# A change to a kernel

A Trainium2 kernel in Tile. Each change is traced through the code before it is run; then its result is given, and at the end why.

## The reference

~~~python
import jax, jax.numpy as jnp
from jax import lax
import numpy as np
D_MODEL = 1024
BATCH = 1
SEQ = 2048
DEPTH = 2
CHUNK = 64
MIX_WIDTH = D_MODEL
ATT_HEADS = 8
ATT_HEAD_DIM = 64
ATT_WIDTH = ATT_HEADS * ATT_HEAD_DIM
LEFT_CHUNKS = 8
BAND = (LEFT_CHUNKS + 1) * CHUNK
REL_CLIP = 256
RET_HEADS = 4
RET_HEAD_DIM = 128
RET_WIDTH = RET_HEADS * RET_HEAD_DIM
SPLIT_WIDTHS = (ATT_WIDTH, ATT_WIDTH, ATT_WIDTH, ATT_WIDTH,
                RET_WIDTH, RET_WIDTH, RET_WIDTH, RET_WIDTH)
IN_WIDTH = sum(SPLIT_WIDTHS)
EPS = 1e-6
ROPE_BASE = 10000.0
NEG_INF = -1e30
kernel_name = "hybrid_chunked_attn_retention"
def rms_norm(x, gain=None):
    xf = x.astype(jnp.float32)
    y = xf * lax.rsqrt(jnp.mean(xf * xf, axis=-1, keepdims=True) + EPS)
    if gain is not None:
        y = y * gain.astype(jnp.float32)
    return y.astype(x.dtype)
def rotary_tables(positions, dim):
    inv_freq = 1.0 / (ROPE_BASE ** jnp.linspace(0.0, 1.0, dim // 2, dtype=jnp.float32))
    ang = positions.astype(jnp.float32)[:, None] * inv_freq[None, :]
    return jnp.cos(ang), jnp.sin(ang)
def apply_rotary(t, cos, sin):
    t1, t2 = jnp.split(t, 2, axis=-1)
    c = cos[None, :, None, :]
    s = sin[None, :, None, :]
    return jnp.concatenate([t1 * c - t2 * s, t1 * s + t2 * c], axis=-1)
def chunked_rel_attention(q, k, v, rel_bias):
    b, s, h, dh = q.shape
    nc = s // CHUNK
    qc = q.astype(jnp.float32).reshape(b, nc, CHUNK, h, dh)
    pad = ((0, 0), (LEFT_CHUNKS * CHUNK, 0), (0, 0), (0, 0))
    kp = jnp.pad(k.astype(jnp.float32), pad).reshape(b, nc + LEFT_CHUNKS, CHUNK, h, dh)
    vp = jnp.pad(v.astype(jnp.float32), pad).reshape(b, nc + LEFT_CHUNKS, CHUNK, h, dh)
    kb = jnp.concatenate([kp[:, j:j + nc] for j in range(LEFT_CHUNKS + 1)], axis=2)
    vb = jnp.concatenate([vp[:, j:j + nc] for j in range(LEFT_CHUNKS + 1)], axis=2)
    scores = jnp.einsum("bnqhd,bnkhd->bnhqk", qc, kb) * (dh ** -0.5)
    q_off = jnp.arange(CHUNK)[:, None] + LEFT_CHUNKS * CHUNK
    k_off = jnp.arange(BAND)[None, :]
    dist = q_off - k_off
    bias = rel_bias.astype(jnp.float32)[:, jnp.clip(dist, -REL_CLIP, REL_CLIP) + REL_CLIP]
    key_pos = (jnp.arange(nc)[:, None] - LEFT_CHUNKS) * CHUNK + k_off
    valid = (key_pos >= 0)[None, :, None, None, :]
    scores = jnp.where(valid, scores + bias[None, None], NEG_INF)
    p = jax.nn.softmax(scores, axis=-1)
    out = jnp.einsum("bnhqk,bnkhd->bnqhd", p, vb)
    return out.reshape(b, s, h * dh)
def chunkwise_retention(q, k, v, cos, sin):
    b, s, h, dk = q.shape
    dv = v.shape[-1]
    nc = s // CHUNK
    q = apply_rotary(q.astype(jnp.float32), cos, sin)
    k = apply_rotary(k.astype(jnp.float32), cos, sin) * (dk ** -0.5)
    v = v.astype(jnp.float32)
    log_g = jnp.log1p(-jnp.exp2(-5.0 - jnp.arange(h, dtype=jnp.float32)))
    idx = jnp.arange(CHUNK, dtype=jnp.float32)
    intra_decay = jnp.exp(jnp.abs(idx[:, None] - idx[None, :])[None] * log_g[:, None, None])
    k_decay = jnp.exp((CHUNK - 1 - idx)[None, :] * log_g[:, None])
    q_decay = jnp.exp((idx + 1.0)[None, :] * log_g[:, None])
    chunk_decay = jnp.exp(CHUNK * log_g)
    qc = q.reshape(b, nc, CHUNK, h, dk)
    kc = k.reshape(b, nc, CHUNK, h, dk)
    vc = v.reshape(b, nc, CHUNK, h, dv)
    att = jnp.einsum("bnihd,bnjhd->bnhij", qc, kc) * intra_decay[None, None]
    o_intra = jnp.einsum("bnhij,bnjhe->bnihe", att, vc)
    kv = jnp.einsum("bnjhd,hj,bnjhe->bnhde", kc, k_decay, vc)
    def step(state, kv_n):
        return state * chunk_decay[None, :, None, None] + kv_n, state
    _, states = lax.scan(step, jnp.zeros((b, h, dk, dv), jnp.float32), jnp.moveaxis(kv, 1, 0))
    states = jnp.moveaxis(states, 0, 1)
    o_inter = jnp.einsum("bnihd,hi,bnhde->bnihe", qc, q_decay, states)
    o = rms_norm(o_intra + o_inter)
    return o.reshape(b, s, h * dv)
def hybrid_layer(x, norm_gain, w_in, w_out, rel_bias, cos, sin):
    b, s, _ = x.shape
    hn = rms_norm(x, norm_gain)
    proj = hn @ w_in.astype(hn.dtype)
    cuts = list(np.cumsum(SPLIT_WIDTHS)[:-1])
    aq, ak, av, ag, rq, rk, rv, rg = jnp.split(proj, cuts, axis=-1)
    ya = chunked_rel_attention(aq.reshape(b, s, ATT_HEADS, ATT_HEAD_DIM),
                               ak.reshape(b, s, ATT_HEADS, ATT_HEAD_DIM),
                               av.reshape(b, s, ATT_HEADS, ATT_HEAD_DIM), rel_bias)
    yr = chunkwise_retention(rq.reshape(b, s, RET_HEADS, RET_HEAD_DIM),
                             rk.reshape(b, s, RET_HEADS, RET_HEAD_DIM),
                             rv.reshape(b, s, RET_HEADS, RET_HEAD_DIM), cos, sin)
    y = jnp.concatenate([ya * jax.nn.silu(ag.astype(jnp.float32)),
                         yr * jax.nn.silu(rg.astype(jnp.float32))], axis=-1).astype(x.dtype)
    return x + y @ w_out.astype(x.dtype)
def setup_inputs(seed: int = 0) -> dict:
    key = jax.random.key(seed)
    kx, kg, ki, ko, kb, kf = jax.random.split(key, 6)
    x = jax.random.normal(kx, (BATCH, SEQ, D_MODEL), jnp.float32)
    positions = jnp.arange(SEQ, dtype=jnp.int32)
    norm_gain = 1.0 + 0.02 * jax.random.normal(kg, (DEPTH, D_MODEL), jnp.float32)
    w_in = jax.random.normal(ki, (DEPTH, D_MODEL, IN_WIDTH), jnp.float32) * D_MODEL ** -0.5
    w_out = jax.random.normal(ko, (DEPTH, MIX_WIDTH, D_MODEL), jnp.float32) * MIX_WIDTH ** -0.5
    rel_bias = 0.1 * jax.random.normal(kb, (DEPTH, ATT_HEADS, 2 * REL_CLIP + 1), jnp.float32)
    final_gain = 1.0 + 0.02 * jax.random.normal(kf, (D_MODEL,), jnp.float32)
    return {"x": x, "positions": positions, "norm_gain": norm_gain, "w_in": w_in,
            "w_out": w_out, "rel_bias": rel_bias, "final_gain": final_gain}
def reference(x, positions, norm_gain, w_in, w_out, rel_bias, final_gain):
    cos, sin = rotary_tables(positions, RET_HEAD_DIM)
    for layer in range(DEPTH):
        x = hybrid_layer(x, norm_gain[layer], w_in[layer], w_out[layer], rel_bias[layer], cos, sin)
    return rms_norm(x, final_gain)
_drawn_inputs = setup_inputs
def setup_inputs(seed=0):
    import zlib
    import numpy as np
    out = dict(_drawn_inputs(seed))
    spreads = {}
    factors = {'rel_bias': 8.0, 'final_gain': 2.703}
    for name, (base, spread) in spreads.items():
        noise = np.random.default_rng([zlib.crc32(name.encode()), seed]).standard_normal(out[name].shape)
        drawn = base * np.exp(spread * noise) if base else spread * noise
        out[name] = __import__('jax').numpy.asarray(drawn.astype(out[name].dtype))
    for name, factor in factors.items():
        out[name] = (out[name] * factor).astype(out[name].dtype)
    return out
~~~

## The kernel

This version passes the check below. Parts that the changes do not touch are left out, as marked.

~~~python
from contextlib import ExitStack
import concourse.bass as bass
import concourse.tile as tile
from concourse import mybir
from concourse.masks import make_identity
from concourse._compat import with_exitstack
F16 = mybir.dt.float16
BF16 = mybir.dt.bfloat16
F32 = mybir.dt.float32
I32 = mybir.dt.int32
AF = mybir.ActivationFunctionType
ALU = mybir.AluOpType
AX = mybir.AxisListType
PSUM = bass.MemoryType.PSUM
DRAM = bass.MemoryType.DRAM
P = 128
EPS = 1e-6
SQRT_HALF_PI = 1.5707963267948966
RELW = 767
NEG = -1e20
LN_PSC = 10 * 0.6931471805599453
@with_exitstack
def hybrid_trunk(ctx: ExitStack, tc: tile.TileContext, x, pos, gain, gcol, w_in, w_out, rel, fgain,
                 invf, dmask, dcol, out):
    nc = tc.nc
    SEQ, D = x.shape
    DEPTH = w_in.shape[0]
    KT = D // P
    NT = SEQ // P
    NS = SEQ // 512
    NSW = 4
    act, dve, pool, pe, sp = nc.scalar, nc.vector, nc.gpsimd, nc.tensor, nc.sync
    cp = ctx.enter_context(tc.tile_pool(name="cp", bufs=1))
    b1 = ctx.enter_context(tc.tile_pool(name="b1", bufs=1))
    b2 = ctx.enter_context(tc.tile_pool(name="b2", bufs=2))
    b3 = ctx.enter_context(tc.tile_pool(name="b3", bufs=3))
    hp = ctx.enter_context(tc.tile_pool(name="hp", bufs=NS))
    w4 = ctx.enter_context(tc.tile_pool(name="w4", bufs=5))
    gp = ctx.enter_context(tc.tile_pool(name="gp", bufs=5))
    dp = ctx.enter_context(tc.tile_pool(name="dp", bufs=1, space=DRAM))
    psD = ctx.enter_context(tc.tile_pool(name="psD", bufs=2, space=PSUM))
    psS = ctx.enter_context(tc.tile_pool(name="psS", bufs=1, space=PSUM))
    psR = ctx.enter_context(tc.tile_pool(name="psR", bufs=4, space=PSUM))
    warm = cp.tile([P, 1], F32, tag="warm", name="warm")
    pool.memset(warm, 0.0)
    act.activation(warm, warm, AF.Exp)
    ones = cp.tile([P, 1], BF16, tag="ones", name="ones")
    pool.memset(ones, 1.0)
    ident = cp.tile([P, P], F32, tag="ident", name="ident")
    make_identity(nc, ident)
    nident = cp.tile([P, P], BF16, tag="nident", name="nident")
    pool.tensor_scalar(nident, ident, -1.0, None, op0=ALU.mult)
    lnsc = cp.tile([P, 1], F32, tag="lnsc", name="lnsc")
    pool.memset(lnsc, LN_PSC)
    mhalf = cp.tile([P, 1], F32, tag="mhalf", name="mhalf")
    pool.memset(mhalf, -0.5)
    invf_sb = cp.tile([P, 1], F32, tag="invf", name="invf_sb")
    gsb = cp.tile([P, DEPTH * KT], F32, tag="gsb", name="gsb")
    msk = cp.tile([P, 4, P], F32, tag="msk", name="msk")
    dcs = cp.tile([P, 12], F32, tag="dcs", name="dcs")
    y_d = [dp.tile([P, D], F32, tag=f"y_d{t}", name=f"y_d{t}") for t in range(NT)]
    x_d = [dp.tile([P, D], F32, tag=f"x_d{t}", name=f"x_d{t}") for t in range(NT)]
    tab_d = [dp.tile([2, P, 512], F32, tag=f"tab{n}", name=f"tab{n}") for n in range(NS)]
    TWO_PI = 6.283185307179586
    P1 = TWO_PI * 4096.0
    PA, PB, PC, PD = 25600.0, 134.0, 1.921875, 84.0 / 16384.0
    PE_ = P1 - PA - PB - PC - PD
    QA = 6.28125
    QB = round((TWO_PI - QA) * 2.0 ** 21) / 2.0 ** 21
    QC = TWO_PI - QA - QB
    MAGIC = 12582912.0
    PI_CL = 3.14159250259399414
    def tables(ns, wks):
        for n, wk in zip(ns, wks):
            ang, k, r, k2 = (wk[:, i, :] for i in range(4))
            pi = k2.bitcast(I32)
            for hf in range(2):
                o = n * 512 + hf * 256
                sp.dma_start(pi[hf * 64:(hf + 1) * 64, :], pos[None, o:o + 256].to_broadcast([64, 256]))
            def mulsub(dst, kk, c):
                dve.scalar_tensor_tensor(out=dst, in0=kk, scalar=-c, in1=dst, op0=ALU.mult, op1=ALU.add)
            def rnd(dst, src, mul):
                dve.tensor_scalar(dst, src, mul, MAGIC, op0=ALU.mult, op1=ALU.add)
                dve.tensor_scalar(dst, dst, -MAGIC, None, op0=ALU.add)
            dve.tensor_copy(ang, pi)
            dve.tensor_scalar(ang, ang, invf_sb[:, 0:1], None, op0=ALU.mult)
            rnd(k, ang, 1.0 / P1)
            for c in (PA, PB, PC):
                mulsub(ang, k, c)
            yield
            dve.tensor_scalar(k2, k, -(PD + PE_), None, op0=ALU.mult)
            dve.tensor_tensor(k2, k2, ang, op=ALU.add)
            rnd(k2, k2, 1.0 / TWO_PI)
            mulsub(ang, k2, QA)
            mulsub(ang, k, PD)
            yield
            mulsub(ang, k2, QB)
            mulsub(ang, k, PE_)
            mulsub(ang, k2, QC)
            yield
            dve.tensor_scalar(ang, ang, PI_CL, -PI_CL, op0=ALU.min, op1=ALU.max)
            dve.tensor_scalar(k, ang, SQRT_HALF_PI, -TWO_PI, op0=ALU.is_gt, op1=ALU.mult)
            dve.tensor_tensor(k, k, ang, op=ALU.add)
            dve.tensor_scalar(k, k, SQRT_HALF_PI, PI_CL, op0=ALU.add, op1=ALU.min)
            yield
        for wk in wks:
            ang, k, r, k2 = (wk[:, i, :] for i in range(4))
            act.activation(r, ang, AF.Sin)
            act.activation(k2, k, AF.Sin)
            dve.tensor_scalar(ang, r, -1.0, None, op0=ALU.mult)
        yield
        for n, wk in zip(ns, wks):
            ang, k, r, k2 = (wk[:, i, :] for i in range(4))
            for hf in range(2):
                sl = slice(hf * 64, hf * 64 + 64)
                cs = slice(hf * 256, hf * 256 + 256)
                sp.dma_start(tab_d[n][0, 0:64, cs], k2[sl, :])
                sp.dma_start(tab_d[n][0, 64:128, cs], k2[sl, :])
                sp.dma_start(tab_d[n][1, 0:64, cs], ang[sl, :])
                sp.dma_start(tab_d[n][1, 64:128, cs], r[sl, :])
            yield
    class St:
        pass
    def pow2_scale(mx, lo, nm):
        e = b2.tile([P, 1], I32, tag="p2e", name=f"e{nm}")
        s = b2.tile([P, 1], I32, tag="p2s", name=f"s{nm}", bufs=8)
        i = b2.tile([P, 1], I32, tag="p2i", name=f"i{nm}", bufs=24)
        dve.tensor_scalar(mx, mx, lo, None, op0=ALU.max)
        dve.tensor_scalar(e, mx.bitcast(I32), 0x7F800000, None, op0=ALU.bitwise_and)
        dve.tensor_scalar(i, e, float(14 << 23), None, op0=ALU.subtract)
        dve.tensor_scalar(s, e, -1.0, float(268 << 23), op0=ALU.mult, op1=ALU.add)
        return s.bitcast(F32), i.bitcast(F32)
    def norm_scale(sq, nm, ig=None, k=14):
        e = b2.tile([P, 1], I32, tag="p2e", name=f"e{nm}")
        s = b2.tile([P, 1], I32, tag="p2s", name=f"s{nm}", bufs=8)
        i = b2.tile([P, 1], I32, tag="p2i", name=f"i{nm}", bufs=24)
        dve.tensor_scalar(e, sq.bitcast(I32), 24, 23, op0=ALU.logical_shift_right, op1=ALU.logical_shift_left)
        dve.tensor_scalar(s, e, -1.0, float((190 + k) << 23), op0=ALU.mult, op1=ALU.add)
        dve.tensor_scalar(i, e, float((64 - k) << 23), None, op0=ALU.add)
        if ig is not None:
            dve.tensor_tensor(i.bitcast(F32), i.bitcast(F32), ig, op=ALU.mult)
        return s.bitcast(F32), i.bitcast(F32)
    gains = {}
    def gain_load(l):
        g = gains[l]
        g.b = cp.tile([P, D], F32, tag="gb", name=f"gb{l}")
        sp.dma_start(g.b, gain[l:l + 1, :].to_broadcast([P, D]))
    def gain_scale(l):
        g = gains[l] = St()
        m = b2.tile([P, KT], F32, tag="gsq", name=f"gsq{l}")
        ss = b2.tile([P, 1], F32, tag="gss", name=f"gss{l}")
        gk = gsb[:, l * KT:(l + 1) * KT]
        dve.tensor_tensor_reduce(out=m, in0=gk, in1=gk, scale=1.0, scalar=0.0, op0=ALU.mult, op1=ALU.add, accum_out=ss)
        s_, i_ = norm_scale(allsum(lowp(ss, f"g{l}"), f"g{l}"), f"g{l}", None, -1)
        g.i = b2.tile([P, 1], F32, tag="gi", name=f"gi{l}")
        g.m = b2.tile([P, 1], F32, tag="gm", name=f"gm{l}")
        g.e = b2.tile([P, 1], F32, tag="ge", name=f"ge{l}")
        dve.tensor_copy(g.i, i_)
        dve.scalar_tensor_tensor(out=g.m, in0=g.i, scalar=2.0 ** -20 / D, in1=g.i, op0=ALU.mult, op1=ALU.mult)
        dve.scalar_tensor_tensor(out=g.e, in0=g.i, scalar=2.0 ** -20 * EPS, in1=g.i, op0=ALU.mult, op1=ALU.mult)
    def mul_cols(tag, a, b, c, nm, bufs=4):
        t_ = b2.tile([P, 1], F32, tag=tag, name=f"{tag}{nm}", bufs=bufs)
        if b is None:
            pool.tensor_scalar(t_, a, c, None, op0=ALU.mult)
        else:
            pool.tensor_scalar(t_, a, c, None, op0=ALU.mult)
            pool.tensor_tensor(t_, t_, b, op=ALU.mult)
        return t_
    hT = {}
    ring = {}
    def rms(xt, m, e, nm, junk, on_dve=False):
        ss = b2.tile([P, 1], F32, tag="ss", name=f"ss{nm}")
        if on_dve:
            dve.tensor_tensor_reduce(out=junk, in0=xt, in1=xt, scale=1.0, scalar=0.0, op0=ALU.mult, op1=ALU.add,
                                     accum_out=ss)
        else:
            act.activation(junk, xt, AF.Square, accum_out=ss)
        dve.tensor_scalar(ss, ss, m, e, op0=ALU.mult, op1=ALU.add)
        rs = b2.tile([P, 1], F32, tag="rs", name=f"rs{nm}")
        pool.tensor_tensor(rs, ss, mhalf, op=ALU.pow)
        return rs
    def norm(l, t, xt, sq_dve=False, mul_dve=False):
        n, a = divmod(t, 4)
        if a == 0:
            hT[l, n] = (hp.tile([P, KT, 512], F16, tag="hTh", name=f"hTh{l}_{n}"),
                        hp.tile([P, KT, 512], F16, tag="hTl", name=f"hTl{l}_{n}"))
        hh, hl = (h_[:, :, a * P:(a + 1) * P] for h_ in hT[l, n])
        nm = f"n{l}_{t}"
        rs = rms(xt if sq_dve else xt.rearrange("p (k c) -> p k c", c=P), gains[l].m, gains[l].e, nm,
                 psS.tile([P, D], F32, tag="S", name=f"pj{nm}") if sq_dve else hh, sq_dve)
# ... lines 191 to 193 left out
        else:
            act.activation(xt, xt, AF.Copy, scale=rs[:, 0:1])
            yield
            pool.tensor_tensor(xt, xt, gains[l].b, op=ALU.mult)
        yield
        transpose_split(xt, hh, hl, nm)
        yield
    def transpose_split(src, dh, dl, nm):
        for h in range(2):
            k0, k1 = h * KT // 2, (h + 1) * KT // 2
            pt = psR.tile([P, KT // 2, P], F32, tag="small", name=f"pt{nm}_{h}")
            for kt in range(k0, k1):
                pe.transpose(pt[:, kt - k0, :], src[:, kt * P:(kt + 1) * P], ident)
            act.activation(dh[:, k0:k1, :], pt, AF.Copy)
            dve.tensor_tensor(dl[:, k0:k1, :], pt, dh[:, k0:k1, :], op=ALU.subtract)
    TSEC = (0, 1, 4, 5)
    VSEC = (2, 6, 3, 7)
    def load_sec(src, nm, halves=False):
        v = src.rearrange("(k p) c -> p k c", p=P)
        if not halves:
            st = w4.tile([P, KT, P], F32, tag="w4", name=f"st{nm}")
            sp.dma_start(st, v)
            return [(st, 0, KT)]
        h = KT // 2
        st = [b2.tile([P, h, P], F32, tag=("rot2", "rot3")[i], name=f"st{nm}_{i}") for i in range(2)]
        for i in range(2):
            sp.dma_start(st[i], v[:, i * h:(i + 1) * h, :])
        return [(st[i], i * h, (i + 1) * h) for i in range(2)]
    def pin(ins):
        if ring.get("pin"):
            tc.keep_in_program_order(ins)
    def sumsq(sts, nm, dst):
        m1 = b2.tile([P, len(sts)], F32, tag="m1", name=f"m1{nm}", bufs=4)
        for i, (st, k0, k1) in enumerate(sts):
            pin(act.activation(st if dst is None else dst[:, k0:k1, :], st, AF.Square, accum_out=m1[:, i:i + 1]))
        if len(sts) == 2:
            dve.tensor_tensor(m1[:, 0:1], m1[:, 0:1], m1[:, 1:2], op=ALU.add)
        return m1[:, 0:1]
    def lowp(m1, nm):
        mb = b2.tile([P, 1], BF16, tag="mb", name=f"mb{nm}", bufs=4)
        dve.tensor_copy(mb, m1)
        return mb
    def allsum(mb, nm):
        ps = psR.tile([P, 512], F32, tag="small", name=f"ms{nm}")
        pe.matmul(ps[:, 0:1], ones.to_broadcast([P, P]), mb, start=True, stop=True)
        m2 = b2.tile([P, 1], F32, tag="m2", name=f"m2{nm}")
        dve.tensor_scalar(m2, ps[:, 0:1], 2.0 ** -60, None, op0=ALU.max)
        return m2
    def convert(sts, dh, dl, s_):
        for (st, k0, k1) in sts:
            pin(act.activation(dh[:, k0:k1, :], st, AF.Copy, scale=s_[:, 0:1]))
        yield
        for (st, k0, k1) in sts:
            pin(dve.scalar_tensor_tensor(out=dl[:, k0:k1, :], in0=st, scalar=s_[:, 0:1], in1=dh[:, k0:k1, :],
                                         op0=ALU.mult, op1=ALU.subtract))
        yield
    class Grp:
        tdone = 0
        vdone = 0
    class Sections:
        def __init__(self, l, s, g, halves=False):
            self.l, self.s, self.g, self.halves = l, s, g, halves
            self.nm = f"T{l}_{s}"
            self.sts, self.sq, self.iv, self.sv = [], [None] * 4, [None] * 4, [None] * 4
            g.h = b3.tile([P, 4, KT, P], F16, tag="wh", name=f"wh{self.nm}")
            g.l = b3.tile([P, 4, KT, P], F16, tag="wl", name=f"wl{self.nm}")
        def load(self, j):
            o = TSEC[j] * 512 + self.s * P
            self.sts.append(load_sec(w_in[self.l, :, o:o + P], f"{self.nm}{j}", self.halves))
        def square(self, j):
            nm = f"{self.nm}{j}"
            self.sq[j] = lowp(sumsq(self.sts[j], nm, self.g.h[:, j]), nm)
        def scale(self, j):
            nm = f"{self.nm}{j}"
            self.sv[j], self.iv[j] = norm_scale(allsum(self.sq[j], nm), nm, gains[self.l].i)
        def halves_(self, j):
            g, iv, nm = self.g, self.iv, self.nm
            yield from convert(self.sts[j], g.h[:, j], g.l[:, j], self.sv[j])
            g.tdone = j + 1
            if j == 1:
                g.c = mul_cols("c", iv[0], iv[1], 2.0 ** 9, nm)
            if j == 2:
                g.urq = mul_cols("urq", iv[2], None, 2.0 ** -10, nm)
            if j == 3:
                g.urk = mul_cols("urk", iv[3], None, 2.0 ** -10, nm)
    def prep_T(l, s, g, halves=False):
        w = Sections(l, s, g, halves)
        w.load(0)
        yield
        for j in range(4):
# ... lines 284 to 290 left out
            w.scale(j)
            yield from w.halves_(j)
    def prep_V(l, s, g):
        nm = f"V{l}_{s}"
        g.vh = b3.tile([P, KT, 512], F16, tag="wh", name=f"wh{nm}")
        g.vl = b3.tile([P, KT, 512], F16, tag="wl", name=f"wl{nm}")
        c0 = s * P
        sts = []
        def ld(j):
            o = VSEC[j] * 512 + c0
            sts.append(load_sec(w_in[l, :, o:o + P], f"{nm}{j}"))
        def cv(j, s_):
            return convert(sts[j], g.vh[:, :, j * P:(j + 1) * P], g.vl[:, :, j * P:(j + 1) * P], s_)
        ld(0)
        ld(1)
        yield
        iv = [None] * 3
        for j in range(2):
            yield
            m1 = lowp(sumsq(sts[j], f"{nm}{j}", g.vh[:, :, j * P:(j + 1) * P]), f"{nm}{j}")
            yield
            yield
            yield
            m = allsum(m1, f"{nm}{j}")
            sv, iv[j] = norm_scale(m, f"{nm}{j}", gains[l].i)
            yield from cv(j, sv)
            ld(2 + j)
        yield
        m2 = sumsq(sts[2], f"{nm}2", g.vh[:, :, 2 * P:3 * P])
        yield
        yield
        m3 = sumsq(sts[3], f"{nm}3", g.vh[:, :, 3 * P:4 * P])
        dve.tensor_tensor(m2, m2, m3, op=ALU.add)
        m2 = lowp(m2, f"{nm}2")
        yield
        yield
        yield
        m = allsum(m2, f"{nm}2")
        sv, iv[2] = norm_scale(m, f"{nm}2", gains[l].i)
        g.urv = mul_cols("urv", iv[1], None, 2.0 ** -10, nm)
        g.ugh = mul_cols("ugh", iv[2], None, 2.0 ** -11, nm)
        g.ka = mul_cols("ka", iv[0], iv[2], 2.0 ** -5, nm)
        gk = mul_cols("gqk", iv[2], dcs[:, 4 + s:5 + s], 2.0 ** -11, nm)
        dve.tensor_tensor(gk, gk, gk, op=ALU.mult)
        dve.reciprocal(gk, gk)
        g.ra = mul_cols("ra", gk, dcs[:, 8 + s:9 + s], 1.0, nm)
        g.re = mul_cols("re", gk, None, EPS, nm)
        yield from cv(2, sv)
        yield from cv(3, sv)
        g.vdone = 4
    def prep_Omax(l, go):
        nm = f"O{l}"
        mm = b2.tile([P, 1], F32, tag="omax", name=f"omax{nm}")
        st = load_sec(w_out[l, :, 0:P], f"{nm}m0")
        for j in range(KT):
# ... lines 346 to 351 left out
            else:
                dve.tensor_tensor(mm, mm, m1, op=ALU.add)
        mm = lowp(mm, nm)
        yield
        yield
        m = allsum(mm, nm)
        sv, iv = norm_scale(m, nm)
        go.os = b2.tile([P, 1], F32, tag="o_s", name=f"o_s{l}")
        go.oi = b2.tile([P, 1], F32, tag="o_i", name=f"o_i{l}")
        dve.tensor_copy(go.os, sv)
        dve.tensor_copy(go.oi, iv)
        yield
    def prep_O(l, c, g, go):
        nm = f"O{l}_{c}"
        g.vh = b3.tile([P, KT, 512], F16, tag="wh", name=f"wh{nm}")
        g.vl = b3.tile([P, KT, 512], F16, tag="wl", name=f"wl{nm}")
        sts = [load_sec(w_out[l, :, c * 512:c * 512 + P], f"{nm}0")]
        yield
        for j in range(4):
            if j < 3:
                o = c * 512 + (j + 1) * P
                sts.append(load_sec(w_out[l, :, o:o + P], f"{nm}{j + 1}"))
            yield from convert(sts[j], g.vh[:, :, j * P:(j + 1) * P], g.vl[:, :, j * P:(j + 1) * P], go.os)
    toep = {}
    def bias_scratch(l, s):
        for hh in range(2):
            h = 2 * s + hh
            d = dp.tile([P * RELW], F32, tag=f"toep{l}_{h}", name=f"toep{l}_{h}")
            sp.dma_start(d.rearrange("(p w) -> p w", w=RELW),
                         rel[l * 8 + h:l * 8 + h + 1, :].to_broadcast([P, RELW]))
            toep[l, h] = d
        yield
    def bias_tiles(l, s, g):
        g.bias = []
        for hh in range(2):
            h = 2 * s + hh
            bt = b3.tile([P, 640], F32, tag="bias", name=f"bias{l}_{h}")
            sp.dma_start(bt, toep[l, h][127:127 + P * (RELW - 1)].rearrange("(p w) -> p w", w=RELW - 1)[:, 0:640])
            pool.memset(bt[64:128, 0:64], NEG)
            pool.memset(bt[0:64, 576:640], NEG)
            g.bias.append(bt)
            yield
    pipe = []
    def flow(k):
        for p_ in list(pipe):
            if len(p_) == 3 - k:
                p_.pop(0)()
                if not p_:
                    pipe.remove(p_)
                break
    deferred = []
    def later(k, fn):
        deferred.append([k, fn])
    def tick():
        due = []
        for d in deferred:
            d[0] -= 1
            if d[0] <= 0:
                due.append(d)
        for d in due:
            deferred.remove(d)
            d[1]()
    def dense_T(l, s, n, g, st):
        hh, hl = hT[l, n]
        nm = f"{l}_{s}_{n}"
        st.tabc = b1.tile([P, 512], F32, tag="tabc", name=f"tabc{nm}")
        st.tabs = b1.tile([P, 512], F32, tag="tabs", name=f"tabs{nm}")
        def evacuate(j, ps):
            if j == 0:
                st.q = b2.tile([P, 2, 512], F16, tag="q", name=f"q{nm}")
                st.ql = b2.tile([P, 512], F16, tag="ql", name=f"ql{nm}")
                qh = b1.tile([P, 512], F16, tag="qh", name=f"qh{nm}")
                act.activation(qh, ps, AF.Copy, scale=2.0 ** -16)
                dve.scalar_tensor_tensor(out=st.ql, in0=ps, scalar=2.0 ** -16, in1=qh, op0=ALU.mult, op1=ALU.subtract)
                for hx in range(2):
                    for half in range(2):
                        sp.dma_start(st.q[half * 64:half * 64 + 64, hx, :], qh[hx * 64:hx * 64 + 64, :])
            elif j == 1:
                st.k = b3.tile([P, 2, 512], F16, tag="k", name=f"k{nm}")
                kh = b1.tile([P, 512], F16, tag="qh", name=f"kh{nm}")
                kl = b1.tile([P, 512], F16, tag="kl", name=f"kl{nm}")
                act.activation(kh, ps, AF.Copy, scale=2.0 ** -16)
                dve.scalar_tensor_tensor(out=kl, in0=ps, scalar=2.0 ** -16, in1=kh, op0=ALU.mult, op1=ALU.subtract)
                sp.dma_start(st.k[0:64, 0, :], kh[0:64, :])
                sp.dma_start(st.k[64:128, 1, :], kh[64:128, :])
                sp.dma_start(st.k[64:128, 0, :], kl[0:64, :])
                sp.dma_start(st.k[0:64, 1, :], kl[64:128, :])
            else:
                u = g.urq if j == 2 else g.urk
                raw = b1.tile([P, 512], F32, tag="raw", name=f"raw{nm}_{j}")
                swp = b1.tile([P, 512], F32, tag="swp", name=f"swp{nm}_{j}")
                rot = b2.tile([P, 512], F32, tag=f"rot{j}", name=f"rot{nm}_{j}")
                act.activation(raw, ps, AF.Copy, scale=u[:, 0:1])
                sp.dma_start(swp[0:64, :], raw[64:128, :])
                sp.dma_start(swp[64:128, :], raw[0:64, :])
                def mul(rot=rot, raw=raw, swp=swp):
                    pool.tensor_tensor(rot, raw, st.tabc, op=ALU.mult)
                    pool.tensor_tensor(swp, swp, st.tabs, op=ALU.mult)
                def add(rot=rot, swp=swp):
                    dve.tensor_tensor(rot, rot, swp, op=ALU.add)
                later(1, mul)
                later(3, add)
                if j == 2:
                    st.rq = rot
                else:
                    st.rk = rot
        first = (l, s, n) == (0, 0, 0)
        if first:
            ps = [psD.tile([P, 512], F32, tag="dense", name=f"dT{nm}_{j}") for j in range(2)]
# ... lines 461 to 465 left out
                        pe.matmul(ps[j][:, cs], w_[:, j, kt, :], h_[:, kt, cs], start=(m == 0), stop=(m == 23))
                        m += 1
                if a == 3:
                    evacuate(j, ps[j])
                yield
        for j in range(2 if first else 0, 4):
            if j == 2:
                sp.dma_start(st.tabc, tab_d[n][0])
                sp.dma_start(st.tabs, tab_d[n][1])
            ps = psD.tile([P, 512], F32, tag="dense", name=f"dT{nm}_{j}")
            while g.tdone <= j:
                pull(1)
            m = 0
            for kt in range(KT):
                for (w_, h_) in ((g.h, hh), (g.h, hl), (g.l, hh)):
# ... lines 481 to 486 left out
    def dense_V(l, s, n, g, st):
        hh, hl = hT[l, n]
        nm = f"{l}_{s}_{n}"
        st.vh = b3.tile([P, 4, 2, 65], F16, tag="vh", name=f"vh{nm}")
        st.vl = b3.tile([P, 4, 2, 65], F16, tag="vl", name=f"vl{nm}")
        pool.memset(st.vh[:, :, :, 64:65], 1.0)
        pool.memset(st.vl[:, :, :, 64:65], 0.0)
        st.rv, st.g = [], []
        while g.vdone < 4:
            pull(1)
        for a in range(4):
            ps = psD.tile([P, 512], F32, tag="dense", name=f"dV{nm}_{a}")
            m = 0
            for kt in range(KT):
                for (w_, h_) in ((g.vh, hh), (g.vl, hh), (g.vh, hl)):
                    pe.matmul(ps, h_[:, kt, a * P:(a + 1) * P], w_[:, kt, :], start=(m == 0), stop=(m == 23))
                    m += 1
                    if m in (8, 16):
                        yield
            rv = gp.tile([P, P], F32, tag="rv", name=f"rv{nm}_{a}")
            gt = gp.tile([P, 256], F32, tag="gt", name=f"gt{nm}_{a}")
            pv_ = ps[:, 0:P].rearrange("p (h d) -> p h d", h=2)
            vh_ = st.vh[:, a, :, 0:64]
            act.activation(vh_, pv_, AF.Copy, scale=2.0 ** -16)
            act.activation(gt, ps[:, 256:512], AF.Tanh, scale=g.ugh[:, 0:1])
            act.activation(rv, ps[:, P:256], AF.Copy, scale=g.urv[:, 0:1])
            dve.scalar_tensor_tensor(out=st.vl[:, a, :, 0:64], in0=pv_, scalar=2.0 ** -16, in1=vh_,
                                     op0=ALU.mult, op1=ALU.subtract)
            dve.scalar_tensor_tensor(out=gt, in0=gt, scalar=1.0, in1=ps[:, 256:512], op0=ALU.add, op1=ALU.mult)
            st.rv.append(rv)
            st.g.append(gt)
            yield
    def attention(l, s, n, g, st, prev):
# ... lines 520 to 524 left out
        def key_tile(u, b):
            tk = 4 * n + u.a - b
            return (st if tk // 4 == n else prev), tk % 4
        def qk(a, hx):
            u = St()
# ... lines 530 to 532 left out
            S = psS.tile([P, 8, P], F32, tag="S", name=f"S{u.nm}")
            cs = slice(a * P, (a + 1) * P)
            r = slice(hx * 64, hx * 64 + 64)
            for b in range(u.nb):
                q_, a_ = key_tile(u, b)
                pe.matmul(S[:, b, :], q_.k[:, hx, a_ * P:(a_ + 1) * P], st.q[:, hx, cs], start=True, stop=False)
                pe.matmul(S[:, b, :], q_.k[r, hx, a_ * P:(a_ + 1) * P], st.ql[r, cs], start=False, stop=True)
            u.t = b2.tile([P, 5, P], F32, tag="sc", name=f"sc{u.nm}")
            dve.scalar_tensor_tensor(out=u.t[:, 0:u.nb], in0=S[:, 0:u.nb], scalar=g.c[:, 0:1],
                                     in1=g.bias[hx].rearrange("p (b q) -> p b q", q=P)[:, 0:u.nb],
                                     op0=ALU.mult, op1=ALU.add)
            u.bm = b1.tile([P, P], F32, tag="bm", name=f"bm{u.nm}")
            dve.tensor_reduce(u.bm, u.t[:, 0:u.nb].rearrange("p b q -> p q b"), axis=AX.X, op=ALU.max)
            return u
        def mx(u):
            sm = psR.tile([P, 512], F32, tag="small", name=f"sm{u.nm}")
            pe.transpose(sm[:, 0:P], u.bm, ident)
            m = b2.tile([P, 1], F32, tag="mq", name=f"mq{u.nm}")
            dve.tensor_reduce(m, sm[:, 0:P], axis=AX.X, op=ALU.max)
            u.mh = b2.tile([P, 1], BF16, tag="mh", name=f"mh{u.nm}")
            u.ml = b2.tile([P, 1], BF16, tag="ml", name=f"ml{u.nm}")
            dve.tensor_copy(u.mh, m)
            dve.tensor_tensor(u.ml, m, u.mh, op=ALU.subtract)
        def rep(u):
            sm = psR.tile([P, 512], F32, tag="small", name=f"mr{u.nm}")
            pe.matmul(sm[:, 0:P], u.mh.to_broadcast([P, P]), nident, start=True, stop=False)
            pe.matmul(sm[:, 0:P], u.ml.to_broadcast([P, P]), nident, start=False, stop=True)
            v = u.t[:, 0:u.nb]
            dve.tensor_tensor(v, v, sm[:, None, 0:P].to_broadcast([P, u.nb, P]), op=ALU.add)
            act.activation(v, v, AF.Exp, bias=lnsc[:, 0:1])
            u.ph = b2.tile([P, 5, P], F16, tag="ph", name=f"ph{u.nm}")
            u.pl = b2.tile([P, 5, P], F16, tag="pl", name=f"pl{u.nm}")
            act.activation(u.ph[:, 0:u.nb], v, AF.Copy)
            pool.tensor_tensor(u.pl[:, 0:u.nb], v, u.ph[:, 0:u.nb], op=ALU.subtract)
        def pv(u):
            t = 4 * n + u.a
            o = psR.tile([P, 512], F32, tag="small", name=f"o{u.nm}")
# ... lines 570 to 575 left out
            rl = b2.tile([P, 1], F32, tag="rl", name=f"rl{u.nm}")
            dve.reciprocal(rl, o[:, 64:65])
            dve.tensor_tensor(rl, rl, g.ka, op=ALU.mult)
            if u.hx == 0:
                ya[u.a] = b2.tile([P, P], F32, tag="ya", name=f"ya{u.nm}")
# ... lines 581 to 600 left out
    def retention(l, s, n, g, st):
        for a in range(4):
# ... lines 603 to 606 left out
            r1 = psR.tile([P, 512], F32, tag="small", name=f"r1{nm}")
            pe.matmul(r1[:, 0:P], st.rk[:, cs], st.rq[:, cs], start=True, stop=True)
            dT = b1.tile([P, P], F32, tag="dT", name=f"dT{nm}")
            if not last:
                pe.transpose(r1[:, P:2 * P], st.rk[:, cs], ident)
                kt_ = b1.tile([P, P], F32, tag="ktok", name=f"ktok{nm}")
# ... lines 613 to 615 left out
            r2 = psR.tile([P, 512], F32, tag="small", name=f"r2{nm}")
# ... lines 617 to 619 left out
            if not last:
                pe.matmul(r2[:, P:2 * P], kt_, st.rv[a], start=True, stop=True)
                ns = b2.tile([P, P], F32, tag="state", name=f"state{nm}")
# ... lines 623 to 628 left out
            ss = b2.tile([P, 1], F32, tag="rss", name=f"rss{nm}")
# ... lines 630 to 632 left out
            def fin(t=t, a=a, r2=r2, ss=ss, nm=nm):
                y = b1.tile([P, P], F32, tag="yr", name=f"yr{nm}")
                dve.scalar_tensor_tensor(out=y, in0=r2[:, 0:P], scalar=ss[:, 0:1], in1=st.g[a][:, P:256],
                                         op0=ALU.mult, op1=ALU.mult)
                sp.dma_start(y_d[t][:, 512 + s * P:512 + (s + 1) * P], y)
            later(1, fin)
            yield
    def y_load(l, t):
        u = St()
        u.nm = f"y{l}_{t}"
        u.t = t
        u.y = w4.tile([P, D], F32, tag="w4", name=f"yy{u.nm}")
        sp.dma_start(u.y, y_d[t])
        return u
    def x_load(l, u):
        u.x = w4.tile([P, D], F32, tag="w4", name=f"xx{u.nm}")
        sp.dma_start(u.x, x[u.t * P:(u.t + 1) * P, :] if l == 0 else x_d[u.t])
    def y_scale(u, go):
        m = b2.tile([P, 1], F32, tag="ym", name=f"ym{u.nm}")
        dve.tensor_reduce(m, u.y, axis=AX.X, op=ALU.max, apply_absolute_value=True)
        sy, iy = pow2_scale(m, 2.0 ** -80, u.nm)
        act.activation(u.y, u.y, AF.Copy, scale=sy[:, 0:1])
        u.sc = b2.tile([P, 1], F32, tag="osc", name=f"osc{u.nm}", bufs=4)
        dve.tensor_tensor(u.sc, iy, go.oi, op=ALU.mult)
    def y_split(u):
        u.h = b1.tile([P, KT, P], F16, tag=("raw", "tabc")[u.t % 2], name=f"yh{u.nm}")
        u.lo = b1.tile([P, KT, P], F16, tag=("swp", "tabs")[u.t % 2], name=f"yl{u.nm}")
        transpose_split(u.y, u.h, u.lo, u.nm)
    def final(t, xt):
        junk = psS.tile([P, D], F32, tag="S", name=f"fj{t}")
        rs = rms(xt, 1.0 / D, EPS, f"f{t}", junk)
        yield
        dve.scalar_tensor_tensor(out=xt, in0=xt, scalar=rs[:, 0:1], in1=ring["fg"], op0=ALU.mult, op1=ALU.mult)
        sp.dma_start(out[t * P:(t + 1) * P, :], xt)
        yield
        yield
    def wout_first(l, go, us):
        us.append(y_load(l, 0))
        x_load(l, us[0])
        us.append(y_load(l, 1))
        for _ in range(3):
            yield
        y_scale(us[0], go)
        yield
        yield
        y_split(us[0])
        y_scale(us[1], go)
        yield
    def wout(l, go, gc, us):
        pnorm = None
        for t in range(NT):
            u = us[t]
            for i in range(6):
                c = i // 3
                if ring["att_done"] and i % 3 == 1:
                    flow(2)
                    flow(1)
                if i in (1, 2, 3, 5) and pnorm is not None:
                    next(pnorm, None)
                if i == 1 and t + 1 < NT:
                    x_load(l, us[t + 1])
                if i == 3 and t + 1 < NT:
                    y_split(us[t + 1])
                    if t + 2 < NT:
                        us.append(y_load(l, t + 2))
                if i == 5 and t + 2 < NT:
                    y_scale(us[t + 2], go)
                if i % 3 == 0:
                    ps = psD.tile([P, 512], F32, tag="dense", name=f"dO{l}_{t}_{c}")
                for m in range(8 * (i % 3), 8 * (i % 3) + 8):
                    kt, w = divmod(m, 3)
                    h_, w_ = ((u.h, gc[c].vh), (u.h, gc[c].vl), (u.lo, gc[c].vh))[w]
                    pe.matmul(ps, h_[:, kt, :], w_[:, kt, :], start=(m == 0), stop=(m == 23))
                if i % 3 == 2:
                    xs = u.x[:, c * 512:(c + 1) * 512]
                    dve.scalar_tensor_tensor(out=xs, in0=ps, scalar=u.sc[:, 0:1], in1=xs, op0=ALU.mult, op1=ALU.add)
                if i < 5:
                    yield
# ... lines 711 to 715 left out
            yield
        if pnorm is not None:
            for _ in pnorm:
                pass
        yield
    bg = []
    def push(gen, steps):
        bg.append([gen, steps])
    def pull(k):
        for _ in range(k):
            while bg:
                try:
                    next(bg[0][0])
                    bg[0][1] -= 1
                    break
                except StopIteration:
                    bg.pop(0)
    def drain(gen):
        for _ in gen:
            pass
    groups = {}
    def grp(l, s):
        if (l, s) not in groups:
            groups[l, s] = Grp()
        return groups[l, s]
    def run(gen, att, thirds):
        left = thirds
        for _ in gen:
            tick()
            if att[0] is not None and next(att[0], att) is att:
                att[0] = None
            ring["att_done"] = att[0] is None
            todo = sum(max(b[1], 0) for b in bg)
            if todo == 0 and bg:
                todo = 1
            if bg:
                pull(min(-(-todo // max(left, 1)), todo))
            left -= 1
    def norms_from_input(ts):
        xt = {}
        def ld(t):
            if t in ts:
                xt[t] = w4.tile([P, D], F32, tag="w4", name=f"xin{t}")
                sp.dma_start(xt[t], x[t * P:(t + 1) * P, :])
        ld(ts[0])
        yield
        for t in ts:
            ld(t + 1)
            yield
            yield from norm(0, t, xt[t], False, True)
    xa = b3.tile([P, 2, D], F32, tag="wh", name="xa")
    xb = b3.tile([P, 2, D], F32, tag="wl", name="xb")
    xs0 = [xa[:, 0, :], xa[:, 1, :], xb[:, 0, :], xb[:, 1, :]]
    states = {}
    st0 = states[0, 0, 0] = St()
    g00 = grp(0, 0)
    W = Sections(0, 0, g00)
    def x_in(t):
        sp.dma_start(xs0[t], x[t * P:(t + 1) * P, :])
    def go_on(*gens):
        for g_ in gens:
            next(g_, None)
    x_in(0)
    sp.dma_start(gsb, gcol)
    W.load(0)
    gain_scale(0)
    gain_load(0)
    x_in(1)
    W.load(1)
    x_in(2)
# ... lines 786 to 790 left out
    sp.dma_start(dcs, dcol)
    nx = [norm(0, t, xs0[t], t % 2 == 0, True) for t in range(4)]
    hv = [W.halves_(j) for j in range(4)]
    go_on(nx[0])
    W.square(0)
    go_on(nx[0])
    W.scale(0)
    go_on(hv[0], nx[0], nx[1], hv[0])
    d0 = dense_T(0, 0, 0, g00, st0)
    go_on(d0, nx[1])
    W.square(1)
    go_on(nx[2], nx[1], d0)
    W.scale(1)
    go_on(hv[1], nx[2], hv[1], hv[1], nx[3])
    t0 = tables([0], [xs0[0].rearrange("p (k c) -> p k c", c=256)])
    W.square(2)
    go_on(d0, d0, nx[2], nx[3])
    W.scale(2)
    go_on(hv[2], d0, d0, hv[2], hv[2], nx[3])
    W.square(3)
    go_on(d0, d0)
    W.scale(3)
    go_on(hv[3], hv[3], hv[3])
    go_on(t0, t0, t0, t0, t0, t0)
    for l in range(1, DEPTH):
        gain_scale(l)
    push(prep_V(0, 0, g00), 23)
    push(bias_scratch(0, 0), 1)
    push(bias_tiles(0, 0, g00), 2)
    push(tables(range(1, NS), [xt_.rearrange("p (k c) -> p k c", c=256) for xt_ in xs0[1:NS]]), 4 * (NS - 1) + 1 + NS - 1)
    att = [None]
    for l in range(DEPTH):
        gO = [Grp(), Grp()]
        go = Grp()
        for s in range(NSW):
            g = grp(l, s)
            for n in range(NS):
                first = (l, s, n) == (0, 0, 0)
                ring["pin"] = (l, s, n) >= (9, 9, 9)
                if not first:
                    st = St()
                    states[l, s, n] = st
                    dT = dense_T(l, s, n, g, st)
                else:
                    st, dT = st0, d0
                if n == 0 and not first:
                    push(bias_scratch(l, s), 1)
                    push(bias_tiles(l, s, g), 2)
                if (l, s) == (0, 0):
                    if n + 1 < NS:
                        push(norms_from_input(range(4 * n + 4, 4 * n + 8)), 21)
                if n == min(1, NS - 1):
                    if s + 1 < NSW:
                        push(prep_T(l, s + 1, grp(l, s + 1)), 25)
                    else:
                        push(prep_O(l, 0, gO[0], go), 9)
                if n == NS - 1 and s == 1 and l + 1 < DEPTH:
                    gain_load(l + 1)
                if n == min(2, NS - 1) and s == 0:
                    push(prep_Omax(l, go), 11)
                run(dT, att, 13 if n == 0 else 24)
                if n == NS - 1:
                    if s + 1 < NSW:
                        push(prep_V(l, s + 1, grp(l, s + 1)), 23)
                    else:
                        push(prep_O(l, 1, gO[1], go), 9)
                if n == NS - 1 and s == NSW - 1:
                    us = []
                    push(wout_first(l, go, us), 6)
                run(dense_V(l, s, n, g, st), att, 24 if n == NS - 1 and s < NSW - 1 else 12)
                if att[0] is not None:
                    drain(att[0])
                att = [attention(l, s, n, g, st, states.get((l, s, n - 1)))]
        pull(1000)
        if l + 1 == DEPTH:
            ring["fg"] = b3.tile([P, D], F32, tag="wh", name="fg")
# ... lines 867 to 869 left out
        if l + 1 < DEPTH:
            push(prep_T(l + 1, 0, grp(l + 1, 0), True), 21)
        run((next(wo) for _ in range(6 * NT - 30 - 6)), att, 6 * NT - 30 - 6)
        pull(1000)
        if l + 1 < DEPTH:
            pV = prep_V(l + 1, 0, grp(l + 1, 0))
            next(pV)
        run(wo, att, 6)
        if l + 1 < DEPTH:
            push(pV, 22)
def _consts():
    import numpy as np
# ... lines 882 to 893 left out
    for h in range(4):
# ... lines 895 to 898 left out
        dcol[:, 8 + h] = g[h] ** (2.0 * (p + 1.0)) / 128.0
    return invf, dmask.astype(np.float32), dcol.astype(np.float32)
def arrays_of(inputs):
    import numpy as np
# ... lines 903 to 905 left out
    dep, d = a["gain"].shape
    a["gcol"] = np.ascontiguousarray(a["gain"].reshape(dep, d // 128, 128).transpose(2, 0, 1).reshape(128, -1))
    a["w_in"] = np.ascontiguousarray(inputs["w_in"])
    a["w_out"] = np.ascontiguousarray(inputs["w_out"])
# ... lines 910 to 914 left out
def kernel(**inputs):
# ... lines 916 to 922 left out
    for name, a in arrays_of(inputs).items():
        arrays[f"in_{name}_dram"] = a
        args.append(nc.dram_tensor(f"in_{name}_dram", a.shape, _mybir.dt.from_np(a.dtype), kind="ExternalInput").ap())
    shape = arrays["in_x_dram"].shape
    args.append(nc.dram_tensor("out_0_dram", shape, _mybir.dt.from_np(_np.dtype("float32")), kind="ExternalOutput").ap())
# ... lines 928 to 932 left out
~~~

## The check

Each version is built for the chip and then run in the instruction-level simulator with its race detector on. The run must end, and the outputs must be finite and agree with the reference within bounds. A version can fail by a data race, a semaphore race, a deadlock, NaN or inf, wrong values, a read of memory that it has not written, or a refusal by the build. The simulator fills memory that was never written with NaN and refuses most reads of bytes that still belong to an earlier tile. Tile gives a tile its slot at its first write; tiles of one tag take their slots in the order in which the code first writes them, while other ready work may be reordered; a deadlock over slots is found when the kernel is built.

## Change 1, to the kernel above

~~~diff
--- before.py
+++ after.py
@@ -118,6 +118,7 @@
                 sp.dma_start(tab_d[n][0, 64:128, cs], k2[sl, :])
                 sp.dma_start(tab_d[n][1, 0:64, cs], ang[sl, :])
                 sp.dma_start(tab_d[n][1, 64:128, cs], r[sl, :])
+            tab_done.add(n)
             yield
     class St:
         pass
@@ -239,10 +240,16 @@
         m2 = b2.tile([P, 1], F32, tag="m2", name=f"m2{nm}")
         dve.tensor_scalar(m2, ps[:, 0:1], 2.0 ** -60, None, op0=ALU.max)
         return m2
-    def convert(sts, dh, dl, s_):
+    def convert(sts, dh, dl, s_, on_pool=False):
         for (st, k0, k1) in sts:
             pin(act.activation(dh[:, k0:k1, :], st, AF.Copy, scale=s_[:, 0:1]))
         yield
+        if on_pool:
+            for (st, k0, k1) in sts:
+                pool.tensor_scalar(st, st, s_[:, 0:1], None, op0=ALU.mult)
+                pool.tensor_tensor(dl[:, k0:k1, :], st, dh[:, k0:k1, :], op=ALU.subtract)
+            yield
+            return
         for (st, k0, k1) in sts:
             pin(dve.scalar_tensor_tensor(out=dl[:, k0:k1, :], in0=st, scalar=s_[:, 0:1], in1=dh[:, k0:k1, :],
                                          op0=ALU.mult, op1=ALU.subtract))
@@ -268,7 +275,7 @@
             self.sv[j], self.iv[j] = norm_scale(allsum(self.sq[j], nm), nm, gains[self.l].i)
         def halves_(self, j):
             g, iv, nm = self.g, self.iv, self.nm
-            yield from convert(self.sts[j], g.h[:, j], g.l[:, j], self.sv[j])
+            yield from convert(self.sts[j], g.h[:, j], g.l[:, j], self.sv[j], (self.l, self.s, j) in ())
             g.tdone = j + 1
             if j == 1:
                 g.c = mul_cols("c", iv[0], iv[1], 2.0 ** 9, nm)
@@ -300,7 +307,8 @@
             o = VSEC[j] * 512 + c0
             sts.append(load_sec(w_in[l, :, o:o + P], f"{nm}{j}"))
         def cv(j, s_):
-            return convert(sts[j], g.vh[:, :, j * P:(j + 1) * P], g.vl[:, :, j * P:(j + 1) * P], s_)
+            return convert(sts[j], g.vh[:, :, j * P:(j + 1) * P], g.vl[:, :, j * P:(j + 1) * P], s_,
+                           (l, s, j) in ((0, 0, 3),))
         ld(0)
         ld(1)
         yield
@@ -416,6 +424,11 @@
         nm = f"{l}_{s}_{n}"
         st.tabc = b1.tile([P, 512], F32, tag="tabc", name=f"tabc{nm}")
         st.tabs = b1.tile([P, 512], F32, tag="tabs", name=f"tabs{nm}")
+        def tab_load():
+            while n not in tab_done:
+                pull(1)
+            sp.dma_start(st.tabc, tab_d[n][0])
+            sp.dma_start(st.tabs, tab_d[n][1])
         def evacuate(j, ps):
             if j == 0:
                 st.q = b2.tile([P, 2, 512], F16, tag="q", name=f"q{nm}")
@@ -437,6 +450,8 @@
                 sp.dma_start(st.k[64:128, 0, :], kl[0:64, :])
                 sp.dma_start(st.k[0:64, 1, :], kl[64:128, :])
             else:
+                if j == 2 and first:
+                    tab_load()
                 u = g.urq if j == 2 else g.urk
                 raw = b1.tile([P, 512], F32, tag="raw", name=f"raw{nm}_{j}")
                 swp = b1.tile([P, 512], F32, tag="swp", name=f"swp{nm}_{j}")
@@ -469,9 +484,8 @@
                     evacuate(j, ps[j])
                 yield
         for j in range(2 if first else 0, 4):
-            if j == 2:
-                sp.dma_start(st.tabc, tab_d[n][0])
-                sp.dma_start(st.tabs, tab_d[n][1])
+            if j == 2 and not first:
+                tab_load()
             ps = psD.tile([P, 512], F32, tag="dense", name=f"dT{nm}_{j}")
             while g.tdone <= j:
                 pull(1)
@@ -719,6 +733,7 @@
                 pass
         yield
     bg = []
+    tab_done = set()
     def push(gen, steps):
         bg.append([gen, steps])
     def pull(k):
@@ -775,8 +790,8 @@
     def go_on(*gens):
         for g_ in gens:
             next(g_, None)
+    sp.dma_start(gsb, gcol)
     x_in(0)
-    sp.dma_start(gsb, gcol)
     W.load(0)
     gain_scale(0)
     gain_load(0)
@@ -811,13 +826,12 @@
     go_on(d0, d0)
     W.scale(3)
     go_on(hv[3], hv[3], hv[3])
-    go_on(t0, t0, t0, t0, t0, t0)
     for l in range(1, DEPTH):
         gain_scale(l)
+    push(t0, 6)
     push(prep_V(0, 0, g00), 23)
     push(bias_scratch(0, 0), 1)
     push(bias_tiles(0, 0, g00), 2)
-    push(tables(range(1, NS), [xt_.rearrange("p (k c) -> p k c", c=256) for xt_ in xs0[1:NS]]), 4 * (NS - 1) + 1 + NS - 1)
     att = [None]
     for l in range(DEPTH):
         gO = [Grp(), Grp()]
@@ -837,6 +851,8 @@
                     push(bias_scratch(l, s), 1)
                     push(bias_tiles(l, s, g), 2)
                 if (l, s) == (0, 0):
+                    if n > 0:
+                        push(tables([n], [xs0[n].rearrange("p (k c) -> p k c", c=256)]), 6)
                     if n + 1 < NS:
                         push(norms_from_input(range(4 * n + 4, 4 * n + 8)), 21)
                 if n == min(1, NS - 1):
~~~

### Trace

1. Hunks in order.
 - `tables` ends each n with `tab_done.add(n)`.
 - `convert` gains an `on_pool` branch with two GpSimd ops per part; it rewrites `st` (tag w4) and writes `dl` (tag wl).
 - `halves_` passes a flag tested against the empty tuple, so it is always false.
 - `prep_V.cv` passes true only for (l,s,j)=(0,0,3).
 - `dense_T` gains `tab_load` (tiles tabc, tabs, DRAM tab_d). For the first tile it is called from `evacuate(2)`, otherwise at j==2.
 - `tab_done = set()` is added.
 - The `gsb` DMA moves ahead of `x_in(0)`.
 - `go_on(t0 x6)` becomes `push(t0, 6)` ahead of `prep_V`. The single tables push for n=1..3 becomes one push of 6 at each n>0.

2. Names. `tab_done` and `pull` are bound in the trunk's body before any generator that uses them is advanced that far. `t0` is created early but first advanced by `pull`. `tables` is a generator, so its body runs only after `tab_done = set()`. Bound in time.

3. Can `tab_load` spin for ever with `bg` empty? For the first tile, d0 is advanced by go_on 1+1+2+2+2 = 8 times. The first part has two j times four a, with a `yield` at each end: 8 yields (the loop headers among the left-out lines of dense_T are not seen). The eighth `next` stops at the eighth yield, so `evacuate(2)` is reached only inside `run`, which starts with t0 at the head of `bg`. For n=1..3 at (0,0), `push(tables([n]...), 6)` precedes `run(dT...)`, and dT is lazy. For later s and l all four n are already in the set. The spin ends.

4. Step count. With one n, `tables` yields 4 in the arithmetic loop, 1 after Sin and 1 after the stores: 6, as pushed; the add comes before the last yield. The `on_pool` branch also gives two yields, so prep_V stays at 1+12+1+2+3+4 = 23.

5. Are norms for tile n+1 traced before `dense_T(0,0,n+1)` reads hT? At n=0 the budget is 6+23+1+2+21 = 53, spread over 13 thirds; any remainder falls in dense_V's run with 12 thirds and 12 yields (3 per a), where the last trip has left=1 and pulls everything. At n=1, 6+21+25 = 52 over 24 thirds, again with dense_V's 12 behind it. The hT writes precede the reads in code order.

6. Who writes tabc and tabs before `mul` reads them? For the first tile, `tab_load` issues both DMAs in `evacuate(2)` ahead of `later(1, mul)`, and `mul` runs on a later tick. The tab_d rows are written by the eight DMAs of `tables` before `tab_done.add(n)`; the loop in `tab_load` guards that those are in the code first, so Tile sees a read after write through tab_d and adds the semaphore wait. All 128 rows and 512 columns of both planes are covered: halves 0:64 and 64:128, cs 0:256 and 256:512.

7. Does pulling inside `evacuate(2)` tangle PSUM? The psD tile `ps` is live there. `tables` allocates no tile at all, since its buffers are views of xs0. prep_V takes only the psR tag "small". No psD tile is asked for by the pulled work.

8. The GpSimd branch. `pool.tensor_scalar(st, st, s_[:, 0:1], ...)` has an F32 [128,8,128] tensor and a [128,1] F32 pointer scalar, all in SBUF; GpSimd is barred from PSUM. Then `pool.tensor_tensor(dl, st, dh)` mixes F32 and F16 in with F16 out, the form `u.pl` already uses. The in-place rewrite of `st` must follow ACT's read of `st` for dh; Tile tracks that write after read. The two GpSimd ops touch the same partitions through `st`, and the dependency is tracked as well. Value: `s_` is built from exponent bits only, a power of two, so st*s_ is exact and the difference equals the fused form.

9. Nobody reads `st` of section 3 afterwards: `sumsq` read it earlier into `g.vh`, and m3 is taken before. `g.vdone = 4` follows `cv(3)`. Closed.

10. The `gsb` move only changes DMA issue order; `gain_scale(0)` still reads gsb after its DMA in code order.

11. Scratch lifetime: xs0[1] is xa[:,1], xs0[2] and xs0[3] are xb[:,0:2]. Their norms finish in the go_on prologue, before any tables use. xs0[0] and xs0[1] belong to xa (tag wh), whose tables(0) and tables(1) precede prep_T(0,1) in the FIFO.

12. xb (tag wl, 3 slots) is different. Order of first writes on wl: xb, g00.l, V00.vl, then T0_1.l. prep_T(0,1) is pushed at n=1 and by step 5 is fully traced during n=1. tables(2) and tables(3), which write and read xb, are traced at n=2 and n=3, after the first write of T0_1.l in code. Previously all tables work preceded it. Question: is there a slot cycle, or an overwrite of xb?

13. A tile's release depends on all its accessors, so T0_1.l cannot take xb's bytes until tables(3) has finished (or until another wl tile is freed). No overwrite follows. A cycle needs tables(2) or (3) to depend on T0_1.l. Its instructions: the pos DMA into xb, DVE arithmetic on xb with invf_sb, ACT Sin on xb, DMAs to tab_d[n], each with its own tag. They allocate no slot in any contested pool and read nothing from prep_T. They become ready independently, and ready work may be moved ahead of the blocked DVE `convert`.

14. What else is held meanwhile? T0_1's four staging tiles can hold four of five w4 slots; the fifth still turns over for the xin tiles 12 to 15. At most four of p2s's 8 slots stay with the blocked scales. Even if all of these stuck, tables(3) needs none of them. Once tables(3) is done xb is released and T0_1.l proceeds; its consumer, `dense_T(0,1,0)`, comes later still. The cost is a later prep_T, not a cycle.

15. Weighing: the riskiest new access is tables(2) and (3) using xb after T0_1.l is first written in code; it is closed by the release depending on every accessor and by `tables` taking no tile of its own. Remaining doubt is whether the builder reorders that far, a deadlock at build if not. Values are unchanged by steps 6 and 8. The forecast is a pass, with deadlock as the main alternative.

Verdict before the run: it passes the check (chance of passing: 77 in 100).

### Result

The version passed the check.

## Why change 1 passed

A near version produced NaN or inf:

~~~text
NonfiniteError: tab0_139 has 65536 nan elements, 100%
~~~

From that version to this one:

~~~diff
--- before.py
+++ after.py
@@ -119,4 +119,5 @@
                 sp.dma_start(tab_d[n][1, 0:64, cs], ang[sl, :])
                 sp.dma_start(tab_d[n][1, 64:128, cs], r[sl, :])
+            tab_done.add(n)
             yield
     class St:
@@ -424,4 +425,9 @@
         st.tabc = b1.tile([P, 512], F32, tag="tabc", name=f"tabc{nm}")
         st.tabs = b1.tile([P, 512], F32, tag="tabs", name=f"tabs{nm}")
+        def tab_load():
+            while n not in tab_done:
+                pull(1)
+            sp.dma_start(st.tabc, tab_d[n][0])
+            sp.dma_start(st.tabs, tab_d[n][1])
         def evacuate(j, ps):
             if j == 0:
@@ -445,4 +451,6 @@
                 sp.dma_start(st.k[0:64, 1, :], kl[64:128, :])
             else:
+                if j == 2 and first:
+                    tab_load()
                 u = g.urq if j == 2 else g.urk
                 raw = b1.tile([P, 512], F32, tag="raw", name=f"raw{nm}_{j}")
@@ -477,7 +485,6 @@
                 yield
         for j in range(2 if first else 0, 4):
-            if j == 2:
-                sp.dma_start(st.tabc, tab_d[n][0])
-                sp.dma_start(st.tabs, tab_d[n][1])
+            if j == 2 and not first:
+                tab_load()
             ps = psD.tile([P, 512], F32, tag="dense", name=f"dT{nm}_{j}")
             while g.tdone <= j:
@@ -727,4 +734,5 @@
         yield
     bg = []
+    tab_done = set()
     def push(gen, steps):
         bg.append([gen, steps])
~~~

The change takes the prologue's `go_on(t0, t0, t0, t0, t0, t0)` away and queues `t0` in `bg`, so the rotary table of tile 0 is no longer certain to be traced before `dense_T` loads it.

In the near version, `run` first advances `d0`, and only in the loop body does it `pull`. `d0` has used its eight prologue steps on j = 0 and 1, so that first advance reaches `if j == 2:` and issues `sp.dma_start(st.tabc, tab_d[n][0])` with no write of `tab_d[0]` traced. Tile orders accesses by the order in which the code traces them, so the load comes before the writes and reads unwritten DRAM. The message fits: one plane is 128 × 512 = 65536 elements, all NaN, and `tab0` is likely `tab_d[0]`.

This version moves the first tile's load into `evacuate(2)`; by then the pulls of `run` have traced `tables` through its eight stores, and `while n not in tab_done: pull(1)` only guards that they come before the load. `tab_done.add(n)` stands after those stores. For later tiles `tables([n])` is pushed before `run(dT...)` and the same loop guards the load. The rule, write traced before read, comes from the code and the message.

On a chip. No chip run of this version is shown, and a pass in the simulator leaves that open.

The trace in hindsight. The forecast was right. Step 6 decided it: the eight writes of `tab_d` are in the code before the load, an order that the loop in `tab_load` guards. Step 3's count of 1+1+2+2+2 = 8 advances also holds and shows why the old place failed. Step 15 ranks the `xb` slot order as the riskiest access, whereas the near version broke at the table load, which step 6 had closed. The pass settles the doubt of steps 12 to 14 that the build might find a slot deadlock. Step 3 rests partly on left-out loop lines of `dense_T`, step 11 on left-out lines of `norm`, and step 14 on left-out lines of `prep_T`.

To carry over. When a producer generator is moved from a fixed place into a background queue, find the first consumer in traced order and check that a line forces the producer's last store to be traced before that consumer's read.
